# Final RMSNorm and output path: squares and gain folded into the last projection loop, per-token scale applied at PSUM evacuation by two engines over seven banks, output stored in five pieces

A Trainium2 kernel in raw Bass, reviewed for correctness before it was run.

## The reference

~~~python
import math
import jax, jax.numpy as jnp
from jax import lax
import numpy as np
D_MODEL = 2048
BATCH = 1
SEQ = 512
DEPTH = 2
DEC_BATCH = 8
DEC_SEQ = 1
PAST_LEN = 4096
PAGE_SIZE = 128
HEAD_DIM = 128
H_HG = 4
H_ML = 6
H_RT = 6
W_HG = H_HG * HEAD_DIM
W_ML = H_ML * HEAD_DIM
W_RT = H_RT * HEAD_DIM
D_MIX = W_HG + W_ML + W_RT
CONV_W = 4
HG_CHUNK = 16
CHUNK = 64
ROPE_BASE = 10000.0
EPS = 1e-6
COL_SIZES = (W_HG, W_HG, W_HG,
             W_ML, W_ML, W_ML, H_ML, H_ML,
             W_RT, W_RT, W_RT,
             D_MIX)
N_IN = sum(COL_SIZES)
kernel_name = 'hymba_hgrn2_mlstm_retnet_step'
def _rmsnorm(x, g):
    xf = x.astype(jnp.float32)
    y = xf * lax.rsqrt(jnp.mean(xf * xf, axis=-1, keepdims=True) + EPS)
    return (y * g.astype(jnp.float32)).astype(x.dtype)
def _to_heads(x, n_heads):
    b, t, _ = x.shape
    return x.reshape(b, t, n_heads, -1).transpose(0, 2, 1, 3).astype(jnp.float32)
def _to_chunks(x, chunk):
    b, h, t = x.shape[:3]
    x = x.reshape((b, h, t // chunk, chunk) + x.shape[3:])
    return jnp.moveaxis(x, 2, 0)
def _from_chunks(x):
    n, b, h, c = x.shape[:4]
    return jnp.moveaxis(x, 0, 2).reshape((b, h, n * c) + x.shape[4:])
def _head_norm(o, gain, center):
    if center:
        o = o - jnp.mean(o, axis=-1, keepdims=True)
    o = o * lax.rsqrt(jnp.mean(o * o, axis=-1, keepdims=True) + EPS)
    b, h, t, d = o.shape
    return o.transpose(0, 2, 1, 3).reshape(b, t, h * d) * gain.astype(jnp.float32)
def _rope(x, pos):
    half = x.shape[-1] // 2
    inv_freq = ROPE_BASE ** (-jnp.arange(half, dtype=jnp.float32) / half)
    ang = pos[:, None] * inv_freq[None, :]
    cos, sin = jnp.cos(ang), jnp.sin(ang)
    x1, x2 = x[..., :half], x[..., half:]
    return jnp.concatenate([x1 * cos - x2 * sin, x1 * sin + x2 * cos], axis=-1)
def _hgrn2_chunked(q, k, v, log_f, s0):
    t = q.shape[2]
    chunk = math.gcd(t, HG_CHUNK)
    mask = jnp.tril(jnp.ones((chunk, chunk), dtype=bool))
    def body(s, inp):
        qc, kc, vc, gc = inp
        b = jnp.cumsum(gc, axis=2)
        inter = jnp.einsum('bhtk,bhkv->bhtv', qc * jnp.exp(b), s)
        diff = b[:, :, :, None, :] - b[:, :, None, :, :]
        decay = jnp.exp(jnp.where(mask[:, :, None], diff, -jnp.inf))
        a = jnp.einsum('bhtk,bhsk,bhtsk->bhts', qc, kc, decay)
        intra = jnp.einsum('bhts,bhsv->bhtv', a, vc)
        b_last = b[:, :, -1:, :]
        s_new = (jnp.exp(b_last[:, :, 0, :])[..., None] * s
                 + jnp.einsum('bhsk,bhsv->bhkv', kc * jnp.exp(b_last - b), vc))
        return s_new, inter + intra
    s_fin, o = lax.scan(body, s0.astype(jnp.float32),
                        (_to_chunks(q, chunk), _to_chunks(k, chunk),
                         _to_chunks(v, chunk), _to_chunks(log_f, chunk)))
    return _from_chunks(o), s_fin
def _mlstm_chunked(q, k, v, ig, lf, c0, n0, m0):
    t = q.shape[2]
    chunk = math.gcd(t, CHUNK)
    mask = jnp.tril(jnp.ones((chunk, chunk), dtype=bool))
    def body(carry, inp):
        c, n, m = carry
        qc, kc, vc, ic, fc = inp
        b = jnp.cumsum(fc, axis=-1)
        d = jnp.where(mask, b[..., :, None] - b[..., None, :] + ic[..., None, :], -jnp.inf)
        m_inter = b + m[..., None]
        m_t = jnp.maximum(m_inter, jnp.max(d, axis=-1))
        inter_w = jnp.exp(m_inter - m_t)
        sc = jnp.einsum('bhtk,bhsk->bhts', qc, kc) * jnp.exp(d - m_t[..., None])
        num = (inter_w[..., None] * jnp.einsum('bhvk,bhtk->bhtv', c, qc)
               + jnp.einsum('bhts,bhsv->bhtv', sc, vc))
        den = inter_w * jnp.einsum('bhk,bhtk->bht', n, qc) + jnp.sum(sc, axis=-1)
        h = num / jnp.maximum(jnp.abs(den), jnp.exp(-m_t))[..., None]
        b_last = b[..., -1]
        w_s = b_last[..., None] - b + ic
        m_new = jnp.maximum(b_last + m, jnp.max(w_s, axis=-1))
        decay_c = jnp.exp(b_last + m - m_new)
        w_s = jnp.exp(w_s - m_new[..., None])
        c_new = decay_c[..., None, None] * c + jnp.einsum('bhs,bhsv,bhsk->bhvk', w_s, vc, kc)
        n_new = decay_c[..., None] * n + jnp.einsum('bhs,bhsk->bhk', w_s, kc)
        return (c_new, n_new, m_new), h
    (c_f, n_f, m_f), o = lax.scan(
        body, (c0.astype(jnp.float32), n0.astype(jnp.float32), m0.astype(jnp.float32)),
        (_to_chunks(q, chunk), _to_chunks(k, chunk), _to_chunks(v, chunk),
         _to_chunks(ig, chunk), _to_chunks(lf, chunk)))
    return _from_chunks(o), c_f, n_f, m_f
def _retention_chunked(q, k, v, s0):
    t, n_heads = q.shape[2], q.shape[1]
    chunk = math.gcd(t, CHUNK)
    mask = jnp.tril(jnp.ones((chunk, chunk), dtype=bool))
    log_g = jnp.log1p(-(2.0 ** (-5.0 - jnp.arange(n_heads, dtype=jnp.float32))))
    j = jnp.arange(chunk, dtype=jnp.float32)
    inter_d = jnp.exp(log_g[:, None] * (j + 1.0))
    rel = jnp.where(mask, j[:, None] - j[None, :], 0.0)
    intra_d = jnp.where(mask, jnp.exp(log_g[:, None, None] * rel), 0.0)
    state_d = jnp.exp(log_g[:, None] * (chunk - 1.0 - j))
    chunk_d = jnp.exp(log_g * chunk)
    def body(s, inp):
        qc, kc, vc = inp
        inter = inter_d[None, :, :, None] * jnp.einsum('bhtk,bhkv->bhtv', qc, s)
        sc = jnp.einsum('bhtk,bhsk->bhts', qc, kc) * intra_d[None]
        intra = jnp.einsum('bhts,bhsv->bhtv', sc, vc)
        s_new = (chunk_d[None, :, None, None] * s
                 + jnp.einsum('bhsk,bhsv->bhkv', kc * state_d[None, :, :, None], vc))
        return s_new, inter + intra
    s_fin, o = lax.scan(body, s0.astype(jnp.float32),
                        (_to_chunks(q, chunk), _to_chunks(k, chunk), _to_chunks(v, chunk)))
    return _from_chunks(o), s_fin
def _layer(x, c, pos, state, lb, g_norm, w_ada, b_ada, w_in, conv_w, conv_b,
           b_i, b_f, skip, w_gn, w_out):
    hg_s, ml_c, ml_n, ml_m, ml_conv, rt_s = state
    t = x.shape[1]
    mod = jax.nn.silu(c) @ w_ada + b_ada
    shift, scale, gate = jnp.split(mod, 3, axis=-1)
    h = _rmsnorm(x, g_norm) * (1.0 + scale[:, None, :]) + shift[:, None, :]
    cols = jnp.split(h @ w_in, np.cumsum(COL_SIZES)[:-1].tolist(), axis=-1)
    hq, hf, hi, mq, mk, mv, mi, mf, rq, rk, rv, z = cols
    lb_h = lb.reshape(H_HG, 1, HEAD_DIM).astype(jnp.float32)
    a = _to_heads(hf, H_HG)
    log_f = jnp.logaddexp(jnp.log(lb_h), jnp.log1p(-lb_h) + jax.nn.log_sigmoid(a))
    k_hg = (1.0 - lb_h) * jax.nn.sigmoid(-a)
    o_hg, hg_s_new = _hgrn2_chunked(_to_heads(hq, H_HG) * HEAD_DIM ** -0.5, k_hg,
                                    _to_heads(hi, H_HG), log_f, hg_s)
    qk_raw = jnp.concatenate([mq, mk], axis=-1)
    xpad = jnp.concatenate([ml_conv.astype(qk_raw.dtype), qk_raw], axis=1)
    conv = conv_b + sum(xpad[:, j:j + t, :] * conv_w[j] for j in range(CONV_W))
    new_conv = xpad[:, t:, :]
    q_c, k_c = jnp.split(jax.nn.silu(conv), 2, axis=-1)
    ig = (mi + b_i).astype(jnp.float32).transpose(0, 2, 1)
    lf = jax.nn.log_sigmoid((mf + b_f).astype(jnp.float32)).transpose(0, 2, 1)
    o_ml, ml_c_new, ml_n_new, ml_m_new = _mlstm_chunked(
        _to_heads(q_c, H_ML), _to_heads(k_c, H_ML) * HEAD_DIM ** -0.5, _to_heads(mv, H_ML),
        ig, lf, ml_c, ml_n, ml_m)
    q_r = _rope(_to_heads(rq, H_RT), pos)
    k_r = _rope(_to_heads(rk, H_RT), pos) * HEAD_DIM ** -0.5
    o_rt, rt_s_new = _retention_chunked(q_r, k_r, _to_heads(rv, H_RT), rt_s)
    o = jnp.concatenate([
        _head_norm(o_hg, w_gn[:W_HG], False),
        _head_norm(o_ml, w_gn[W_HG:W_HG + W_ML], True) + skip * q_c.astype(jnp.float32),
        _head_norm(o_rt, w_gn[W_HG + W_ML:], True)], axis=-1)
    o = o.astype(x.dtype) * jax.nn.silu(z)
    y = x + gate[:, None, :] * (o @ w_out)
    return y, (hg_s_new, ml_c_new, ml_n_new, ml_m_new, new_conv, rt_s_new)
def setup_inputs(seed: int = 0) -> dict:
    key = jax.random.key(seed)
    ks = jax.random.split(key, 24)
    def nrm(k, shape, s):
        return s * jax.random.normal(k, shape, dtype=jnp.float32)
    return {
        'x_prompt': nrm(ks[0], (BATCH, SEQ, D_MODEL), 1.0),
        'x_sample': nrm(ks[1], (DEC_BATCH, DEC_SEQ, D_MODEL), 1.0),
        'state_hgrn': nrm(ks[2], (DEPTH, DEC_BATCH, H_HG, HEAD_DIM, HEAD_DIM), 0.5),
        'state_mlstm_C': nrm(ks[3], (DEPTH, DEC_BATCH, H_ML, HEAD_DIM, HEAD_DIM), 0.5),
        'state_mlstm_n': nrm(ks[4], (DEPTH, DEC_BATCH, H_ML, HEAD_DIM), 0.5),
        'state_mlstm_m': nrm(ks[5], (DEPTH, DEC_BATCH, H_ML), 1.0),
        'state_mlstm_conv': nrm(ks[6], (DEPTH, DEC_BATCH, CONV_W - 1, 2 * W_ML), 1.0),
        'state_ret': nrm(ks[7], (DEPTH, DEC_BATCH, H_RT, HEAD_DIM, HEAD_DIM), 0.5),
        'c_prompt': nrm(ks[8], (BATCH, D_MODEL), 1.0),
        'c_sample': nrm(ks[9], (DEC_BATCH, D_MODEL), 1.0),
        'g_norm': 1.0 + nrm(ks[10], (DEPTH, D_MODEL), 0.02),
        'w_ada': nrm(ks[11], (DEPTH, D_MODEL, 3 * D_MODEL), 0.5 * D_MODEL ** -0.5),
        'b_ada': nrm(ks[12], (DEPTH, 3 * D_MODEL), 0.02),
        'w_in': nrm(ks[13], (DEPTH, D_MODEL, N_IN), D_MODEL ** -0.5),
        'hgrn_lb': nrm(ks[14], (DEPTH, W_HG), 1.0),
        'mlstm_conv_w': nrm(ks[15], (DEPTH, CONV_W, 2 * W_ML), CONV_W ** -0.5),
        'mlstm_conv_b': nrm(ks[16], (DEPTH, 2 * W_ML), 0.02),
        'mlstm_b_i': nrm(ks[17], (DEPTH, H_ML), 0.1),
        'mlstm_b_f': jnp.linspace(3.0, 6.0, H_ML, dtype=jnp.float32)[None, :] + nrm(ks[18], (DEPTH, H_ML), 0.1),
        'mlstm_skip': 1.0 + nrm(ks[19], (DEPTH, W_ML), 0.02),
        'w_gn': 1.0 + nrm(ks[20], (DEPTH, D_MIX), 0.02),
        'w_out': nrm(ks[21], (DEPTH, D_MIX, D_MODEL), D_MIX ** -0.5),
        'g_final': 1.0 + nrm(ks[22], (D_MODEL,), 0.02),
    }
def reference(x_prompt, x_sample, state_hgrn, state_mlstm_C, state_mlstm_n, state_mlstm_m,
              state_mlstm_conv, state_ret, c_prompt, c_sample, g_norm, w_ada, b_ada, w_in,
              hgrn_lb, mlstm_conv_w, mlstm_conv_b, mlstm_b_i, mlstm_b_f, mlstm_skip, w_gn,
              w_out, g_final):
    f32 = jnp.float32
    lb_cum = jnp.cumsum(jax.nn.softmax(hgrn_lb.astype(f32), axis=0), axis=0)
    lb_all = lb_cum - lb_cum[0:1]
    b_p, t_p = x_prompt.shape[0], x_prompt.shape[1]
    t_s = x_sample.shape[1]
    pos_p = jnp.arange(t_p, dtype=f32)
    pos_s = PAST_LEN + jnp.arange(t_s, dtype=f32)
    init_p = (jnp.zeros((b_p, H_HG, HEAD_DIM, HEAD_DIM), f32),
              jnp.zeros((b_p, H_ML, HEAD_DIM, HEAD_DIM), f32),
              jnp.zeros((b_p, H_ML, HEAD_DIM), f32),
              jnp.zeros((b_p, H_ML), f32),
              jnp.zeros((b_p, CONV_W - 1, 2 * W_ML), x_prompt.dtype),
              jnp.zeros((b_p, H_RT, HEAD_DIM, HEAD_DIM), f32))
    yp, ys = x_prompt, x_sample
    new_p, new_s = [], []
    for l in range(DEPTH):
        lw = (g_norm[l], w_ada[l], b_ada[l], w_in[l], mlstm_conv_w[l], mlstm_conv_b[l],
              mlstm_b_i[l], mlstm_b_f[l], mlstm_skip[l], w_gn[l], w_out[l])
        yp, sp = _layer(yp, c_prompt, pos_p, init_p, lb_all[l], *lw)
        st_l = (state_hgrn[l], state_mlstm_C[l], state_mlstm_n[l], state_mlstm_m[l],
                state_mlstm_conv[l], state_ret[l])
        ys, ss = _layer(ys, c_sample, pos_s, st_l, lb_all[l], *lw)
        new_p.append(sp)
        new_s.append(ss)
    y_prompt = _rmsnorm(yp, g_final)
    y_sample = _rmsnorm(ys, g_final)
    hgrn_p = jnp.stack([s[0] for s in new_p])
    mlstm_C_p = jnp.stack([s[1] for s in new_p])
    mlstm_n_p = jnp.stack([s[2] for s in new_p])
    mlstm_m_p = jnp.stack([s[3] for s in new_p])
    mlstm_conv_p = jnp.stack([s[4] for s in new_p])
    ret_p = jnp.stack([s[5] for s in new_p])
    hgrn_s = jnp.stack([s[0] for s in new_s])
    mlstm_C_s = jnp.stack([s[1] for s in new_s])
    mlstm_n_s = jnp.stack([s[2] for s in new_s])
    mlstm_m_s = jnp.stack([s[3] for s in new_s])
    mlstm_conv_s = jnp.stack([s[4] for s in new_s])
    ret_s = jnp.stack([s[5] for s in new_s])
    return (y_prompt, y_sample, hgrn_p, mlstm_C_p, mlstm_n_p, mlstm_m_p, mlstm_conv_p, ret_p,
            hgrn_s, mlstm_C_s, mlstm_n_s, mlstm_m_s, mlstm_conv_s, ret_s)
_drawn_inputs = setup_inputs
def setup_inputs(seed=0):
    import zlib
    import numpy as np
    out = dict(_drawn_inputs(seed))
    spreads = {}
    factors = {'mlstm_skip': 8.0, 'w_gn': 8.0, 'g_final': 2.826}
    for name, (base, spread) in spreads.items():
        noise = np.random.default_rng([zlib.crc32(name.encode()), seed]).standard_normal(out[name].shape)
        drawn = base * np.exp(spread * noise) if base else spread * noise
        out[name] = __import__('jax').numpy.asarray(drawn.astype(out[name].dtype))
    for name, factor in factors.items():
        out[name] = (out[name] * factor).astype(out[name].dtype)
    return out
~~~

## The kernel before

This version passed the check below.

Parts that the change does not touch are left out, as marked.

~~~python
from contextlib import ExitStack
import numpy as np
import concourse.bass as bass
from concourse import mybir
F32 = mybir.dt.float32
F32R = mybir.dt.float32r
U8 = mybir.dt.uint8
ALU = mybir.AluOpType
ACT = mybir.ActivationFunctionType
P = 128
DEPTH, D, T, NS, HD = 2, 2048, 512, 8, 128
KB = D // P
TOK = T + NS
HALF = TOK // 2
CH = 128
NC = T // CH
H_HG, H_ML, H_RT = 4, 6, 6
NH = H_HG + H_ML + H_RT
W_HG, W_ML, W_RT = H_HG * HD, H_ML * HD, H_RT * HD
COL_HG = (W_HG, 0, 2 * W_HG)
COL_ML = (3 * W_HG, 3 * W_HG + W_ML, 3 * W_HG + 2 * W_ML)
COL_GATES = 3 * W_HG + 3 * W_ML
COL_RT = tuple(COL_GATES + 2 * H_ML + j * W_RT for j in range(3))
COL_Z = COL_GATES + 2 * H_ML + 3 * W_RT
CONV_W = 4
PAD = CONV_W - 1
EPS = 1e-6
SCALE = HD ** -0.5
PAST = 4096
LEVELS = 7
ADA_N = 512
ADA_GROUPS = 3 * D // ADA_N
ADA_K = 2
ADA_PIECES = KB // ADA_K
ADA_SLOTS = 5
ADA_PAIRS = ADA_GROUPS * ADA_PIECES // 2
RAW = 4
LOW_CUT = 4
TILES = 4 * NH + KB
R_GN, R_SKIP, R_CW = 0, NH, NH + H_ML
R_CB = R_CW + CONV_W * 2 * H_ML
R_NORM = R_CB + 2 * H_ML
R_LB = R_NORM + KB
N_PRM = R_LB + DEPTH * H_HG
N_BIAS = 3 * KB + KB
C_ID, C_NEG = 0, 128
C_SUM = 256
C_ONE = C_SUM + 9
C_PAIR = C_ONE + 128
N_CST = C_PAIR + 2
HC_D, HC_IN, HC_ST, HC_CD, HC_G = 0, 128, 640, 641, 645
N_HC = 653
GR = 98
KINDS = ["hg"] * H_HG + ["ml"] * H_ML + ["rt"] * H_RT
BASE = {"hg": 0, "ml": H_HG, "rt": H_HG + H_ML}
COUNT = {"hg": H_HG, "ml": H_ML, "rt": H_RT}
COLS = {"hg": COL_HG, "ml": COL_ML, "rt": COL_RT}
STORES = {"hg": 2, "ml": 9, "rt": 2}
# ... lines 59 to 95 left out
def program(nc, x_prompt, x_sample, st_hg, st_c, st_n, st_m, st_conv, st_rt, c_prompt, c_sample, g_norm,
# ... lines 97 to 99 left out
    with ExitStack() as ctx:
        def sb(name, *shape, dt=F32):
            return ctx.enter_context(nc.sbuf_tensor(name, list(shape), dt))
        def sem(name):
            return ctx.enter_context(nc.semaphore(name))
        pj = ctx.enter_context(nc.psum_tensor("pj", [P, 4, 512], F32))
        mx = ctx.enter_context(nc.psum_tensor("mx", [P, 4, 512], F32))
        cst = sb("cst", P, N_CST)
        lmask = sb("lmask", P, LEVELS * 128, dt=U8)
        with nc.sbuf_tensor("rows", [P, 2 * KB * TOK], F32) as rows_t:
# ... lines 110 to 166 left out
        y_kept = nc.dram_tensor("y_kept", [DEPTH, P, KB * TOK], F32, kind="Internal").ap()
# ... lines 168 to 184 left out
        xt_ready, xt_taken = sem("xt_ready"), sem("xt_taken")
        silu_c, sct_ready, sct_taken = sem("silu_c"), sem("sct_ready"), sem("sct_taken")
        init_done, c_exp, lb_diff, lb_ln = sem("init_done"), sem("c_exp"), sem("lb_diff"), sem("lb_ln")
        lb_log, lb_exp = sem("lb_log"), sem("lb_exp")
        prm_tr, prm_taken = sem("prm_tr"), sem("prm_taken")
        ada_taken, ada_sum, mod_ready = sem("ada_taken"), sem("ada_sum"), sem("mod_ready")
        ms_ready, rs_made = sem("ms_ready"), sem("rs_made")
        sq_ready, sq_used, rs_ready = sem("sq_ready"), sem("sq_used"), sem("rs_ready")
        h_hi, hn_ready, h_ready, hs_ready = sem("h_hi"), sem("hn_ready"), sem("h_ready"), sem("hs_ready")
        taken = sem("taken")
        out_added = sem("out_added")
        head_done = sem("head_done")
        ps = {n: sem("p_" + n) for n in ("score", "tr", "u", "o", "back", "cback",
                                         "conv", "bcast", "ostr")}
        vs = {n: sem("v_" + n) for n in ("qk", "a", "chain", "ss", "ho", "blk", "lev", "pred",
                                         "conv_q", "conv_k", "ls", "lsz", "r", "qd", "osc", "nrow", "kw", "d1", "var")}
        as_ = {n: sem("a_" + n) for n in ("vt", "kt", "sr", "l1", "kk", "cvc", "iw",
                                          "cvo", "dt", "lg", "silu", "lgz", "z", "ct", "rs")}
        gsem = {n: sem("g_" + n) for n in ("proj", "a1", "v1", "a2", "tr", "col", "v2")}
        stored, hist_in, rope_in = sem("stored"), sem("hist_in"), sem("rope_in")
        state_in, nrow_in, hc_in = ([sem(f"{n}{j}") for j in range(2)] for n in ("state_in", "nrow_in", "hc_in"))
        fin_n, fin_t, fin_e, out_st = sem("fin_n"), sem("fin_t"), sem("fin_e"), sem("out_st")
        xrow = rows_t[:, 0:4 * D].rearrange("p (b d) -> p b d", b=4)
        crow, srow, e_row = (rows_t[0:n, (4 + m) * D:(5 + m) * D] for m, n in enumerate((9, NS, 9)))
        yrow, ysrow = xrow, srow
        def scorec(l, kind, i, x):
            before = l * (H_HG * (LEVELS + 1) + H_ML + H_RT)
            if kind == "hg":
                return i * (LEVELS + 1) + (before + x)
            return i + (before + H_HG * (LEVELS + 1) + (H_ML if kind == "rt" else 0) + x)
        def fold(m):
            if m == 0:
                return t3[:, 0:T]
            if m == LEVELS:
                return sm[:, 16:16 + NC]
            return dt[:, T - (T >> (m - 1)):T - (T >> m)]
        def kdec(m):
            return k[:, 0:T] if m == 0 else lev[:, m - 1, :]
        def ada_slot(piece):
            s = piece % ADA_SLOTS
            at = levf[:, 2 * ADA_N * s:2 * ADA_N * (s + 1)] if s < 3 else xv[:, 2 * ADA_N * (s - 3):2 * ADA_N * (s - 2)]
            return at.rearrange("p (k n) -> p k n", k=ADA_K)
        def ada_quarter(pair):
            return pair * 6 // 5
        def head_of(l, h):
            kind = KINDS[h]
            i = h - BASE[kind]
# ... lines 232 to 236 left out
        def _(e):
            def load(t, par, src):
                e.wait_ge(lo_done, t - 1)
                for b in range(2):
                    e.dma_start(raw[:, 2 * par + b, :].rearrange("p (k n) -> p k n", k=KB // 2),
                                src[:, b * KB // 2:(b + 1) * KB // 2, :]).then_inc(raw_in[par], 16)
            e.dma_start(cst[:], cst_d).then_inc(const_in, 16)
            e.dma_start(levf[:, 0:LEVELS * 128], lm_d).then_inc(const_in, 16)
# ... lines 245 to 248 left out
            for l in range(DEPTH):
# ... lines 250 to 255 left out
                for r0, r1, src in (
# ... lines 257 to 261 left out
                        (R_LB, N_PRM, hgrn_lb.rearrange("l (r d) -> (l r) d", d=HD))):
                    e.dma_start(prow[r0:r1, :], src).then_inc(prm_in, 16)
                e.dma_start(brow[0:3 * KB, :], b_ada[l].rearrange("(r d) -> r d", d=HD)).then_inc(prm_in, 16)
                e.dma_start(brow[3 * KB:N_BIAS, :], g_final.rearrange("(r d) -> r d", d=HD)).then_inc(prm_in, 16)
# ... lines 266 to 280 left out
                e.dma_start(gb[0:H_ML, 1:2], b_f[l].rearrange("(h a) -> h a", a=1)).then_inc(gates_in, 16)
                e.dma_start(m6[:], st_m[l].rearrange("b h -> h b"), allow_slow_non_contiguous=True).then_inc(gates_in, 16)
                if l == 0:
                    e.wait_ge(xt_taken, KB)
                    e.wait_ge(sct_taken, 2)
                else:
                    e.wait_ge(out_added, l * KB)
                e.dma_start(y_kept[l], o[:].rearrange("p k t -> p (k t)")).then_inc(y_saved, 16)
                e.dma_start(conv_s[l, :, 0:PAD - 1, :], st_conv[l, :, 1:PAD, :]).then_inc(stored, 16)
# ... lines 290 to 296 left out
                def fetch(h):
# ... lines 298 to 301 left out
                    if kind == "ml":
                        if n:
                            e.wait_ge(as_["cvc"], n)
                        for j in range(2):
                            cs = slice(i * HD + j * W_ML, (i + 1) * HD + j * W_ML)
                            e.dma_start(cvr[:, j, :], st_conv[l, :, :, cs].rearrange("b r d -> (b r) d")).then_inc(hist_in, 16)
                        for s in range(2):
                            e.dma_start(nr2[s:GR:32, g % 2, :], st_n[l, s::2, i, :]).then_inc(nrow_in[g % 2], 16)
                    if kind == "rt":
                        e.dma_start(hc2[:, g % 2, :], hc_d[i]).then_inc(hc_in[g % 2], 16)
                def store(h):
                    kind, i, n, g, _t = head_of(l, h)
                    if h == H_HG:
                        e.dma_start(m_p[l].rearrange("b h -> h b"), g4[:, 3, NC - 1:NC],
                                    allow_slow_non_contiguous=True).then_inc(stored, 16)
                        e.dma_start(m_s[l].rearrange("b h -> h b"), g8[:, 3, :],
                                    allow_slow_non_contiguous=True).then_inc(stored, 16)
                    if kind == "ml":
                        e.wait_ge(as_["cvo"], n + 1)
                        for j in range(2):
                            cs = slice(i * HD + j * W_ML, (i + 1) * HD + j * W_ML)
                            e.dma_start(conv_p[l, 0, :, cs], cvo[0:PAD, j, :]).then_inc(stored, 16)
                            e.dma_start(conv_s[l, :, PAD - 1, cs], cvo[PAD:PAD + NS, j, :]).then_inc(stored, 16)
                    e.wait_ge(vs["ss"], g + 1)
                    e.dma_start(state[kind][1][l, :, i].rearrange("b k v -> k b v"), ss2[:, g % 2]).then_inc(stored, 16)
                    if kind == "ml":
# ... lines 328 to 330 left out
                        e.dma_start(n_p[l, 0, i:i + 1].rearrange("h d -> d h"), st[:, NC - 1, HD:HD + 1],
                                    allow_slow_non_contiguous=True).then_inc(stored, 16)
                        e.wait_ge(as_["ct"], n + 1)
                        e.dma_start(c_p[l, 0, i], ct[:]).then_inc(stored, 16)
# ... lines 335 to 362 left out
                def y_load(n):
                    if n >= 4:
                        e.wait_ge(out_added, l * KB + n - 3)
                    e.dma_start(y_tile(n)[:], y_kept[l, :, n * TOK:(n + 1) * TOK]).then_inc(y_in[n % 4], 16)
                def ada_load(piece):
                    if piece >= ADA_SLOTS:
                        e.wait_ge(ada_used, ADA_GROUPS * ADA_PIECES + piece - ADA_SLOTS + 1)
                    n, s = divmod(piece, ADA_PIECES)
                    e.dma_start(ada_slot(piece), w_ada[1].rearrange("(k p) n -> p k n", p=P)
                                [:, ADA_K * s:ADA_K * (s + 1), n * ADA_N:(n + 1) * ADA_N]).then_inc(adb_in[piece % ADA_SLOTS], 16)
                for n in range(3):
                    y_load(n)
                loaded = 0
                for n in range(2, KB):
                    load(t + n, n % 2, wo[:, :, n * P:(n + 1) * P])
                    if n + 1 < KB:
                        y_load(n + 1)
                    if l == 0:
                        used = 2 * sum(ada_quarter(p) < 4 * n - 6 for p in range(ADA_PAIRS))
                        for piece in range(loaded, min(used + ADA_SLOTS, 2 * ADA_PAIRS)):
                            ada_load(piece)
                            loaded = piece + 1
                for piece in range(loaded if l == 0 else 2 * ADA_PAIRS, 2 * ADA_PAIRS):
                    ada_load(piece)
            e.wait_ge(fin_e, KB + 4)
            e.dma_start(y_p[0].rearrange("(b p) d -> p b d", p=P), yrow).then_inc(out_st, 16)
            e.dma_start(y_s.rearrange("b t d -> (b t) d"), ysrow).then_inc(out_st, 16)
            e.wait_ge(out_st, 32)
            e.wait_ge(stored, 16 * (stores_before(DEPTH * NH) - 1))
        @block.gpsimd
        def _(e):
            def low(t, par):
                e.wait_ge(hi_done, t + 1)
                w = raw[:, 2 * par:2 * par + 2, :].rearrange("p a b -> p (a b)")
                for c in range(LOW_CUT):
                    cs = slice(c * KB * P // LOW_CUT, (c + 1) * KB * P // LOW_CUT)
                    last = e.tensor_tensor(wlo[:, par, cs], w[:, cs], whi[:, par, cs].bitcast(F32), ALU.subtract)
                last.then_inc(lo_done, 1)
            def low_o(l, kb):
                e.wait_ge(o_hi, l * KB + kb + 1)
                e.tensor_tensor(hl[:, kb, :], o[:, kb, :], hh[:, kb, :].bitcast(F32), ALU.subtract).then_inc(o_lo, 1)
            for l in range(DEPTH):
                for j in range(2):
                    low(l * TILES + j, j)
                for i in range(0, NH):
                    for j in range(2, 6):
                        low(i * 4 + (l * TILES + j), j % 2)
                for kb in range(KB):
                    low_o(l, kb)
# ... lines 412 to 414 left out
        def _(e):
            def quarter(par, part, ready=None, l=0, parts=4):
                for kb in range(KB // parts * part, KB // parts * (part + 1)):
                    if ready is not None:
                        e.wait_ge(ready, l * KB + kb + 1)
                    for m, (w, x) in enumerate(((whi, hh), (whi, hl), (wlo, hh))):
# ... lines 421 to 424 left out
                return last
            def tr(out, src, n):
                return e.transpose(out, src, cst[0:n, C_ID:C_ID + n])
            def turn(out, src, n):
                return e.matmul(out, src, cst[0:n, C_ID:C_ID + n], start=True, stop=True)
            e.wait_ge(const_in, 32)
# ... lines 431 to 445 left out
            e.wait_ge(sct_taken, 2)
            def norm(n):
                for kb in range(KB):
                    e.wait_ge(sq_ready, n * KB + kb + 1)
# ... lines 450 to 453 left out
            for l in range(DEPTH):
                t0 = l * TILES
                if l:
                    e.wait_ge(out_added, l * KB)
                e.wait_ge(prm_in, (l + 1) * 128)
                tr(mx[:, 1, 0:N_PRM], prow[0:N_PRM, :], N_PRM)
                tr(mx[:, 1, 128:128 + N_BIAS], brow[0:N_BIAS, :], N_BIAS).then_inc(prm_tr, 1)
                def ada_columns(n, at, bank, before):
                    e.wait_ge(ada_taken, before + n + 1)
# ... lines 463 to 514 left out
                def gates():
# ... lines 516 to 535 left out
                        e.matmul(mx[:, 3, 64:64 + H_ML * NS], cst[0:H_ML, C_ONE:C_ONE + 128],
                                 lev[0:H_ML, 5, 64:64 + H_ML * NS], start=True, stop=True).then_inc(gsem["tr"], 1)
                        e.wait_ge(gsem["col"], l + 1)
                bcast = {}
                def hooks_of(h):
# ... lines 541 to 558 left out
                        def rows():
# ... lines 560 to 567 left out
                            if h + 1 < NH and KINDS[h + 1] == "ml":
                                e.wait_ge(hist_in, 32 * (l * H_ML + h + 2 - H_HG))
                                for j in range(2):
                                    last = tr(mx[:, 3, 384 + 24 * j:384 + 24 * j + 24], cvr[:, j, :], NS * PAD)
                            last.then_inc(ps["tr"], 1)
                        def scores():
                            e.wait_ge(vs["qk"], g + 1)
# ... lines 575 to 636 left out
                        def ml_os():
# ... lines 638 to 640 left out
                            last.then_inc(ps["ostr"], 1)
                            tr(mx[:, 3, 128:256], st[:, NC - 1, 0:HD], P).then_inc(ps["cback"], 1)
                        def back():
                            if kind == "ml":
                                e.wait_ge(as_["ct"], n + 1)
                            e.wait_ge(vs["ho"], g + 1)
                            for c in range(NC):
                                tr(mx[:, 2, c * CH:(c + 1) * CH], ho[:, c, :], P)
                            tr(mx[:, 3, 0:GR], hos[0:GR, :], GR).then_inc(ps["back"], 1)
                        def ml_first():
                            for j, row in enumerate((r6, iw6)):
# ... lines 652 to 679 left out
                def out_part(n, part):
                    if part == 0:
                        e.wait_ge(lo_done, t0 + 4 * NH + n + 1)
                        if n >= 2:
                            e.wait_ge(out_added, l * KB + n - 1)
                        else:
                            e.wait_ge(taken, (l + 1) * NH * 4 + n + 1)
                    last = quarter(n % 2, part, o_lo if n == 0 else None, l)
                    if part == 3:
                        last.then_inc(tile_done, 1)
                for part in range(3):
                    for n in range(2):
                        out_part(n, part)
                        if (n, part) == (0, 1):
                            late[5][0]()
                e.wait_ge(head_done, (l + 1) * NH + 1)
                for n in range(KB):
                    for part in range(0 if n > 1 else 3, 4):
                        out_part(n, part)
                        if l == 0:
                            for pair in range(ADA_PAIRS):
                                if ada_quarter(pair) == (4 * n + part - 6 if n > 1 else n):
                                    ada_pair(pair)
                if l == 0:
                    ada_columns(ADA_GROUPS - 1, (qd, dt), 2, ADA_GROUPS)
            e.wait_ge(out_added, DEPTH * KB)
            norm(DEPTH)
            for b in range(4):
                for m in range(4):
                    i = 4 * b + m
                    e.wait_ge(fin_n, 4 * m + 4 if b == 0 else KB)
                    if i >= 4:
                        e.wait_ge(fin_e, i - 3)
                    for c in range(4):
                        last = tr(pj[:, i % 4, c * P:(c + 1) * P], o[:, 4 * m + c, b * P:(b + 1) * P], P)
                    last.then_inc(fin_t, 1)
            e.wait_ge(rs_ready, 1)
            for kb in range(KB):
                last = tr(mx[0:NS, kb // 4, (kb % 4) * P:(kb % 4 + 1) * P], o[:, kb, T:TOK], P)
            last.then_inc(fin_t, 1)
        @block.scalar
        def _(e):
            def act(out, in_, func, **kw):
                return e.activation(out, in_, func, **kw)
            e.preload_act_table_set("natural_log_exp_and_others")
            e.wait_ge(x_in, 64)
            act(e_row, crow, ACT.Exp, scale=-1.0).then_inc(c_exp, 1)
            e.drain().then_inc(taken, 2)
            e.wait_ge(sct_ready, 1)
            e.wait_ge(init_done, 1)
            act(sct[:, :, 0:9], mx[:, 2, 0:9 * KB].rearrange("p (k s) -> p k s", s=9), ACT.Copy).then_inc(sct_taken, 1)
            e.wait_ge(sct_ready, 2)
            act(o[:, :, T:TOK], mx[:, 3, 0:NS * KB].rearrange("p (k s) -> p k s", s=NS), ACT.Copy).then_inc(sct_taken, 1)
            for kb in range(KB):
                e.wait_ge(xt_ready, kb + 1)
                act(o[:, kb, 0:T], pj[:, kb % 4, :], ACT.Copy).then_inc(xt_taken, 1)
            def high(t, half, par, used=True):
                e.wait_ge(raw_in[par], half * 32)
                if used:
                    e.wait_ge(tile_done, t - 1)
                act(whi[:, par, :], raw[:, 2 * par:2 * par + 2, :].rearrange("p a b -> p (a b)"), ACT.Copy).then_inc(hi_done, 1)
            def high_o(l, kb):
                act(hh[:, kb, :], o[:, kb, :], ACT.Copy).then_inc(o_hi, 1)
            def norm(n):
                for kb in range(KB):
                    if n * KB + kb >= 2:
# ... lines 746 to 749 left out
                e.drain()
                act(t3[:], t3[:], ACT.Exp, scale=-0.5).then_inc(rs_made, 1)
            for l in range(DEPTH):
                e.wait_ge(prm_tr, l + 1)
                act(prm[:], mx[:, 1, 0:N_PRM], ACT.Copy).then_inc(prm_taken, 1)
                act(bia[:], mx[:, 1, 128:128 + N_BIAS], ACT.Copy).then_inc(prm_taken, 1)
                def ada_take(n, at, banks, before):
                    e.wait_ge(ada_used, (before + n + 1) * ADA_PIECES)
                    if n >= 2:
                        e.wait_ge(ada_sum, before + n - 1)
                    act(at[n % 2][:, 0:512], banks[:, n % 2, :], ACT.Copy).then_inc(ada_taken, 1)
                for n in range(0 if l else ADA_GROUPS):
                    ada_take(n, (t1, t2), pj, 0)
                e.wait_ge(mod_ready, l + 1)
                if l:
                    e.wait_ge(lb_diff, 1)
                    act(lbc[:, 2, :], lbc[:, 2, :], ACT.Exp, scale=-1.0)
                    e.drain()
                    act(lbc[:, 2, :], lbc[:, 2, :], ACT.Ln, bias=1.0).then_inc(lb_ln, 1)
                    e.wait_ge(lb_log, 1)
                    act(lbv[:], lbc[:, 0:2, :], ACT.Exp).then_inc(lb_exp, 1)
                norm(l)
                for j in range(2):
# ... lines 773 to 776 left out
                def gates():
# ... lines 778 to 787 left out
                        e.drain()
                        act(t3[0:H_ML, :], t3[0:H_ML, :], ACT.Ln, bias=1.0).then_inc(gsem["a1"], 1)
                        e.wait_ge(gsem["v1"], l + 1)
                        act(iw6, iw6, ACT.Exp)
# ... lines 792 to 794 left out
                        act(g8[:, 0:2, :], g8[:, 4:6, :], ACT.Exp)
                        act(g8[:, 2, :], g8[:, 3, :], ACT.Exp, scale=-1.0).then_inc(gsem["a2"], 1)
                def head(h):
                        kind, i, n, g, t0 = head_of(l, h)
                        hc = hc2[:, g % 2]
                        def take(j, dst, off, scale=1.0, swapped=None):
                            t = t0 + j
                            e.wait_ge(tile_done, t + 1)
# ... lines 803 to 811 left out
                        def rows(scaled):
                            e.wait_ge(ps["tr"], g + 1)
                            act(sr[0:GR], mx[0:GR, 3, 0:3 * HD].rearrange("p (j d) -> p j d", j=3), ACT.Copy).then_inc(as_["sr"], 1)
                            if h + 1 < NH and KINDS[h + 1] == "ml":
                                act(cvc[:], mx[:, 3, 384:432].rearrange("p (j r) -> p j r", j=2), ACT.Copy).then_inc(as_["cvc"], 1)
                            act(vt[:, :, 0:HD], mx[:, 1, :].rearrange("p (c d) -> p c d", c=NC), ACT.Copy).then_inc(as_["vt"], 1)
                            if scaled == "ml":
                                for c in range(NC):
# ... lines 820 to 823 left out
                            last.then_inc(as_["kt"], 1)
                        def log1p_exp(dst, src):
                            act(dst, src, ACT.Abs)
                            e.drain()
                            act(dst, dst, ACT.Exp, scale=-1.0)
                            e.drain()
                            return act(dst, dst, ACT.Ln, bias=1.0)
                        def silu(dst, src, name, count):
                            e.wait_ge(vs[name], n + 1)
                            log1p_exp(dst, src).then_inc(as_["lg"], 1)
                            e.wait_ge(vs["ls"], count)
                            act(dst, dst, ACT.Exp).then_inc(as_["silu"], 1)
                        if kind == "rt":
                            take(0, x0, PAD, swapped=t3)
# ... lines 838 to 841 left out
                        elif kind == "ml":
                            take(0, x0, PAD)
                            e.wait_ge(ps["bcast"], n + 1)
                            act(iw, mx[:, 1, :], ACT.Copy).then_inc(as_["iw"], 1)
                            e.wait_ge(vs["r"], n + 1)
                            act(dt[:], dt[:], ACT.Exp).then_inc(as_["dt"], 1)
                            silu(t3[:], t1[:], "conv_q", 2 * n + 1)
                            take(1, x1, PAD)
                            e.wait_ge(ps["conv"], n + 1)
                            e.wait_ge(stored, 16 * stores_before(g))
                            act(cvo[:], mx[0:PAD + NS, 2, 0:2 * HD].rearrange("p (j d) -> p j d", j=2), ACT.Copy).then_inc(as_["cvo"], 1)
                            silu(t4[:], t2[:], "conv_k", 2 * n + 2)
                            take(2, v, 0)
                            rows("ml")
                        else:
# ... lines 857 to 862 left out
                            if g:
                                e.wait_ge(ps["back"], g)
                            act(k[:], t4[:], ACT.Exp, bias=lbc[:, 1, i:i + 1]).then_inc(as_["kk"], 1)
                            take(1, x1, PAD, SCALE)
                            take(2, v, 0)
# ... lines 868 to 873 left out
                        e.drain()
                        log1p_exp(zw[:], z[:]).then_inc(as_["lgz"], 1)
                        if h + 1 == NH:
                            for kb in range(4, 10):
                                high_o(l, kb)
                        if kind == "ml":
                            e.wait_ge(ps["cback"], n + 1)
                            e.wait_ge(stored, 16 * stores_before(g))
                            act(ct[:], mx[:, 3, 128:256], ACT.Copy).then_inc(as_["ct"], 1)
                        e.wait_ge(vs["lsz"], g + 1)
                        act(zw[:], zw[:], ACT.Exp).then_inc(as_["z"], 1)
                        e.wait_ge(vs["var"], g + 1)
                        act(rstd[:], bag[:, :, 1], ACT.Ln)
                        e.drain()
                        act(rstd[:], rstd[:], ACT.Exp, scale=-0.5).then_inc(as_["rs"], 1)
                for h in range(NH):
                    if h == H_HG:
                        gates()
                    head(h)
                for kb in range(10, KB - 1):
                    high_o(l, kb)
                e.wait_ge(head_done, (l + 1) * NH + 1)
                high_o(l, KB - 1)
                for n in range(2, KB + 2):
                    if n < KB:
                        t = l * TILES + 4 * NH + n
                        high(t, t // 2 + 1, n % 2)
                    if l == 0:
                        for j in range(ADA_GROUPS):
                            if (ada_quarter(4 * j + 3) + 6) // 4 == n - 1:
                                ada_take(j, (qd, dt), mx, ADA_GROUPS)
            e.wait_ge(out_added, DEPTH * KB)
            norm(DEPTH)
            for i in range(16):
                e.wait_ge(fin_t, i + 1)
                act(yrow[:, i // 4, (i % 4) * 512:(i % 4 + 1) * 512], pj[:, i % 4, :], ACT.Copy).then_inc(fin_e, 1)
            e.wait_ge(fin_t, 17)
            for b in range(4):
                act(ysrow[:, b * 512:(b + 1) * 512], mx[0:NS, b, :], ACT.Copy).then_inc(fin_e, 1)
        @block.vector
        def _(e):
            def tt(out, a_, b_, op):
                return e.tensor_tensor(out, a_, b_, op)
            def ts(out, a_, s1, s2, op0, op1=None):
                return e.tensor_scalar(out, a_, s1, s2, op0, op1) if op1 is not None else e.tensor_scalar(out, a_, s1, None, op0)
            def stt(out, a_, s, b_, op0, op1):
                return e.scalar_tensor_tensor(out=out, in0=a_, scalar=s, in1=b_, op0=op0, op1=op1)
            def bc(ap, axis, n):
                return ap.unsqueeze(axis).broadcast_to([*ap.shape[:axis], n, *ap.shape[axis:]])
            def absolute(out, a_):
                return stt(out, a_, -1.0, a_, ALU.mult, ALU.max)
            def chunk_sums(out, a_, r):
                for c in range(NC):
                    cs = slice(c * CH, (c + 1) * CH)
                    e.tensor_tensor_scan(out[:, cs], ones[r, :], a_[:, cs], 0.0, ALU.mult, ALU.add)
            M, A_, S_, MAX, MIN = ALU.mult, ALU.add, ALU.subtract, ALU.max, ALU.min
            e.memset(sct[:], 0.0)
            e.memset(x0[:, 0:PAD], 0.0)
            e.memset(x1[:, 0:PAD], 0.0)
            e.memset(g4[:], 0.0)
# ... lines 934 to 937 left out
            e.drain().then_inc(init_done, 1)
            e.sem_inc(head_done, 1)
            e.wait_ge(c_exp, 1)
            ts(e_row, e_row, 1.0, None, A_)
            e.drain()
            e.reciprocal(e_row, e_row)
# ... lines 944 to 946 left out
            ts(lmask[:], levf[:, 0:LEVELS * 128], 0.5, None, ALU.is_gt)
            def norm(n, last=False):
                e.wait_ge(sq_used, (n + 1) * KB)
                for b in range(2):
# ... lines 951 to 953 left out
            for l in range(DEPTH):
# ... lines 955 to 957 left out
                e.drain()
                stt(ag[:], mod[:, KB:2 * KB, :], 1.0, bc(prm[:, R_NORM:R_NORM + KB], 2, 9), A_, M).then_inc(mod_ready, 1)
                lb0, lb1 = prm[:, R_LB:R_LB + H_HG], prm[:, R_LB + H_HG:R_LB + 2 * H_HG]
                if l == 0:
# ... lines 962 to 989 left out
                for kb in range(KB + 1):
                    if kb < KB:
                        stt((t1, t2)[kb % 2][:, 0:T], o[:, kb, 0:T], ag[:, kb, 0:1], t3[:, 0:T], M, M).then_inc(hn_ready, 1)
                    if kb:
                        e.wait_ge(h_hi, l * KB + kb)
# ... lines 995 to 998 left out
                def gates():
                        G = slice(0, H_ML)
# ... lines 1001 to 1031 left out
                        e.drain().then_inc(gsem["v2"], 1)
                        e.wait_ge(gsem["tr"], l + 1)
                        e.tensor_copy(gcol[:, :, 0:3, :].rearrange("p h w c -> p w c h"),
                                      mx[:, 1, 0:96].rearrange("p (w c x) -> p w c x", w=3, x=8)[:, :, :, 0:H_ML])
# ... lines 1036 to 1042 left out
                for h in range(NH):
# ... lines 1044 to 1047 left out
                        gain = prm[:, R_GN + h:R_GN + h + 1]
                        def log_sigmoid(dst, src, name):
                            stt(dst, src, 0.0, dst, MIN, S_)
                            e.drain().then_inc(vs[name], 1)
                        def blocks(src, dst):
                            tt(dst.rearrange("p (s d) -> p s d", s=2), bc(src, 1, 2), bc(pair, 2, HD), M)
                        def rope(j, dst):
# ... lines 1055 to 1263 left out
                        if kind == "ml":
                            e.wait_ge(as_["ct"], n + 1)
                            ts(t2[:], q[:], prm[:, R_SKIP + i:R_SKIP + i + 1], None, M)
                            e.drain()
                            stt(t2[:, 0:T], mx[:, 2, :], gain, t2[:, 0:T], M, A_)
                            stt(by_pair(t2[:, T:TOK]), ho_s, gain, by_pair(t2[:, T:TOK]), M, A_)
                            e.drain()
                            tt(dst, t2[:], z[:], M)
                        else:
                            stt(dst[:, 0:T], mx[:, 2, :], gain, z[:, 0:T], M, M)
                            stt(by_pair(dst[:, T:TOK]), ho_s, gain, by_pair(z[:, T:TOK]), M, M)
                        e.drain().then_inc(head_done, 1)
                for n in range(KB):
                    e.wait_ge(y_in[n % 4], (l * (KB // 4) + n // 4 + 1) * 16)
                    e.wait_ge(tile_done, l * TILES + 4 * NH + n + 1)
                    gt, yt = mod[:, 2 * KB + n, :], y_tile(n)
                    p0, p1 = pj[:, 2 * (n % 2), 0:HALF], pj[:, 2 * (n % 2) + 1, 0:HALF]
                    stt(o[:, n, 0:HALF], p0, gt[:, 0:1], yt[:, 0:HALF], M, A_)
                    stt(o[:, n, HALF:T], p1[:, 0:T - HALF], gt[:, 0:1], yt[:, HALF:T], M, A_)
                    tt(sm[:, 0:NS], p1[:, T - HALF:HALF], gt[:, 1:9], M)
                    e.drain()
                    tt(o[:, n, T:TOK], yt[:, T:TOK], sm[:, 0:NS], A_)
                    e.drain().then_inc(out_added, 1)
            norm(DEPTH)
            e.drain().then_inc(rs_ready, 1)
            for kb in range(KB):
                stt(o[:, kb, :], o[:, kb, :], bia[:, 3 * KB + kb:3 * KB + kb + 1], t3[:], M, M).then_inc(fin_n, 1)
_IN = ["x_prompt", "x_sample", "state_hgrn", "state_mlstm_C", "state_mlstm_n", "state_mlstm_m", "state_mlstm_conv",
       "state_ret", "c_prompt", "c_sample", "g_norm", "w_ada", "b_ada", "w_in", "hgrn_lb", "mlstm_conv_w",
       "mlstm_conv_b", "mlstm_b_i", "mlstm_b_f", "mlstm_skip", "w_gn", "w_out", "g_final"]
def _states(b):
    return [(DEPTH, b, H_HG, HD, HD), (DEPTH, b, H_ML, HD, HD), (DEPTH, b, H_ML, HD), (DEPTH, b, H_ML),
            (DEPTH, b, PAD, 2 * W_ML), (DEPTH, b, H_RT, HD, HD)]
_OUT = [(1, T, D), (NS, 1, D)] + _states(1) + _states(NS)
def kernel(**inputs):
    import concourse.bacc as bacc
    from concourse.bass_utils import run_bass_kernel_spmd as run
    nc = bacc.Bacc("TRN2", target_bir_lowering=False, num_devices=1, dynamic_dma_scratch_size=1024)
    arrays, args = {}, []
    given = [(n, np.ascontiguousarray(inputs[n])) for n in _IN] + list(zip(("cst", "hc", "rope", "lm"), constants()))
    for name, arr in given:
        arrays["in_" + name] = arr
        args.append(nc.dram_tensor("in_" + name, arr.shape, mybir.dt.from_np(arr.dtype), kind="ExternalInput").ap())
    for i, shape in enumerate(_OUT):
        args.append(nc.dram_tensor(f"out_{i}", shape, F32, kind="ExternalOutput").ap())
    program(nc, *args)
    r = run(nc, [arrays], core_ids=[0])
    return tuple(r.results[0][f"out_{i}"] for i in range(len(_OUT)))
~~~

## The change

The change shortens the tail after the last layer. As each output block is finished, VectorE adds its squares into `zw` and multiplies the block by `g_final`, so TensorE can begin transposing before the last block is ready. Five one-column matmuls against `ones` give the per-token sums of squares with tokens on partitions, and the reciprocal root becomes a per-partition scale applied while PSUM is copied out. ScalarE and VectorE share the twenty evacuations, and each 128-row block of the result is stored as soon as it is complete.

~~~diff
--- before.py
+++ after.py
@@ -202,12 +202,24 @@
                                           "cvo", "dt", "lg", "silu", "lgz", "z", "ct", "rs")}
         gsem = {n: sem("g_" + n) for n in ("proj", "a1", "v1", "a2", "tr", "col", "v2")}
         stored, hist_in, rope_in = sem("stored"), sem("hist_in"), sem("rope_in")
         state_in, nrow_in, hc_in = ([sem(f"{n}{j}") for j in range(2)] for n in ("state_in", "nrow_in", "hc_in"))
-        fin_n, fin_t, fin_e, out_st = sem("fin_n"), sem("fin_t"), sem("fin_e"), sem("out_st")
+        fin_n, fin_t, out_st = sem("fin_n"), sem("fin_t"), sem("out_st")
+        fin_acc, fin_sum, fin_ms, fin_rs = sem("fin_acc"), sem("fin_sum"), sem("fin_ms"), sem("fin_rs")
+        fin_act, fin_dve = sem("fin_act"), sem("fin_dve")
         xrow = rows_t[:, 0:4 * D].rearrange("p (b d) -> p b d", b=4)
         crow, srow, e_row = (rows_t[0:n, (4 + m) * D:(5 + m) * D] for m, n in enumerate((9, NS, 9)))
         yrow, ysrow = xrow, srow
+        FIN = [(0, m) for m in range(4)] + [(4, m) for m in range(4)] + [(b, m) for b in range(1, 4) for m in range(4)]
+        def fin_bank(i):
+            return (mx[:, 0], mx[:, 1], pj[:, 0], pj[:, 1], mx[:, 2], pj[:, 2], pj[:, 3])[i % 7]
+        def fin_out(i):
+            b, m = FIN[i]
+            return ysrow[:, m * 512:(m + 1) * 512] if b == 4 else yrow[:, b, m * 512:(m + 1) * 512]
+        def fin_rows(i):
+            return slice(0, NS if FIN[i][0] == 4 else P)
+        def fin_freed(e, i):
+            e.wait_ge(fin_dve if i % 2 else fin_act, i // 2 + 1)
         def scorec(l, kind, i, x):
             before = l * (H_HG * (LEVELS + 1) + H_ML + H_RT)
             if kind == "hg":
                 return i * (LEVELS + 1) + (before + x)
@@ -383,12 +395,17 @@
                             ada_load(piece)
                             loaded = piece + 1
                 for piece in range(loaded if l == 0 else 2 * ADA_PAIRS, 2 * ADA_PAIRS):
                     ada_load(piece)
-            e.wait_ge(fin_e, KB + 4)
-            e.dma_start(y_p[0].rearrange("(b p) d -> p b d", p=P), yrow).then_inc(out_st, 16)
-            e.dma_start(y_s.rearrange("b t d -> (b t) d"), ysrow).then_inc(out_st, 16)
-            e.wait_ge(out_st, 32)
+            for b in (0, 4, 1, 2, 3):
+                last = FIN.index((b, 3))
+                fin_freed(e, last - 1)
+                fin_freed(e, last)
+                if b == 4:
+                    e.dma_start(y_s.rearrange("b t d -> (b t) d"), ysrow).then_inc(out_st, 16)
+                else:
+                    e.dma_start(y_p[0, b * P:(b + 1) * P, :], yrow[:, b, :]).then_inc(out_st, 16)
+            e.wait_ge(out_st, 80)
             e.wait_ge(stored, 16 * (stores_before(DEPTH * NH) - 1))
         @block.gpsimd
         def _(e):
             def low(t, par):
@@ -701,23 +718,29 @@
                                 if ada_quarter(pair) == (4 * n + part - 6 if n > 1 else n):
                                     ada_pair(pair)
                 if l == 0:
                     ada_columns(ADA_GROUPS - 1, (qd, dt), 2, ADA_GROUPS)
+            def turned(i):
+                b, m = FIN[i]
+                e.wait_ge(fin_n, 4 * m + 4)
+                if i >= 7:
+                    fin_freed(e, i - 7)
+                n = NS if b == 4 else P
+                for c in range(4):
+                    src = o[:, 4 * m + c, T:TOK] if b == 4 else o[:, 4 * m + c, b * P:(b + 1) * P]
+                    last = tr(fin_bank(i)[0:n, c * P:(c + 1) * P], src, P)
+                last.then_inc(fin_t, 1)
+            for i in range(3):
+                if i == 2:
+                    e.wait_ge(out_added, DEPTH * KB - 1)
+                turned(i)
+            e.wait_ge(fin_acc, 1)
+            for b in range(4):
+                e.matmul(mx[:, 3, b:b + 1], zw[:, b * P:(b + 1) * P], ones[:, 0:1], start=True, stop=True)
+            e.matmul(mx[0:NS, 3, 4:5], zw[:, T:TOK], ones[:, 0:1], start=True, stop=True).then_inc(fin_sum, 1)
             e.wait_ge(out_added, DEPTH * KB)
-            norm(DEPTH)
-            for b in range(4):
-                for m in range(4):
-                    i = 4 * b + m
-                    e.wait_ge(fin_n, 4 * m + 4 if b == 0 else KB)
-                    if i >= 4:
-                        e.wait_ge(fin_e, i - 3)
-                    for c in range(4):
-                        last = tr(pj[:, i % 4, c * P:(c + 1) * P], o[:, 4 * m + c, b * P:(b + 1) * P], P)
-                    last.then_inc(fin_t, 1)
-            e.wait_ge(rs_ready, 1)
-            for kb in range(KB):
-                last = tr(mx[0:NS, kb // 4, (kb % 4) * P:(kb % 4 + 1) * P], o[:, kb, T:TOK], P)
-            last.then_inc(fin_t, 1)
+            for i in range(3, len(FIN)):
+                turned(i)
         @block.scalar
         def _(e):
             def act(out, in_, func, **kw):
                 return e.activation(out, in_, func, **kw)
@@ -901,16 +924,19 @@
                     if l == 0:
                         for j in range(ADA_GROUPS):
                             if (ada_quarter(4 * j + 3) + 6) // 4 == n - 1:
                                 ada_take(j, (qd, dt), mx, ADA_GROUPS)
-            e.wait_ge(out_added, DEPTH * KB)
-            norm(DEPTH)
-            for i in range(16):
+            e.wait_ge(fin_ms, 1)
+            for r, cs in ((slice(0, P), slice(0, 4)), (slice(0, NS), slice(4, 5))):
+                act(sm[r, cs], sm[r, cs], ACT.Ln)
+                e.drain()
+                last = act(sm[r, cs], sm[r, cs], ACT.Exp, scale=-0.5)
+                e.drain()
+            last.then_inc(fin_rs, 1)
+            for i in range(0, len(FIN), 2):
+                b, r = FIN[i][0], fin_rows(i)
                 e.wait_ge(fin_t, i + 1)
-                act(yrow[:, i // 4, (i % 4) * 512:(i % 4 + 1) * 512], pj[:, i % 4, :], ACT.Copy).then_inc(fin_e, 1)
-            e.wait_ge(fin_t, 17)
-            for b in range(4):
-                act(ysrow[:, b * 512:(b + 1) * 512], mx[0:NS, b, :], ACT.Copy).then_inc(fin_e, 1)
+                act(fin_out(i), fin_bank(i)[r], ACT.Copy, scale=sm[r, b:b + 1]).then_inc(fin_act, 1)
         @block.vector
         def _(e):
             def tt(out, a_, b_, op):
                 return e.tensor_tensor(out, a_, b_, op)
@@ -1283,12 +1309,27 @@
                     tt(sm[:, 0:NS], p1[:, T - HALF:HALF], gt[:, 1:9], M)
                     e.drain()
                     tt(o[:, n, T:TOK], yt[:, T:TOK], sm[:, 0:NS], A_)
                     e.drain().then_inc(out_added, 1)
-            norm(DEPTH)
-            e.drain().then_inc(rs_ready, 1)
-            for kb in range(KB):
-                stt(o[:, kb, :], o[:, kb, :], bia[:, 3 * KB + kb:3 * KB + kb + 1], t3[:], M, M).then_inc(fin_n, 1)
+                    if l == DEPTH - 1:
+                        tt(zw[:] if n == 0 else z[:], o[:, n, :], o[:, n, :], M)
+                        e.drain()
+                        if n:
+                            tt(zw[:], zw[:], z[:], A_)
+                            e.drain()
+                        if n == KB - 1:
+                            e.sem_inc(fin_acc, 1)
+                        ts(o[:, n, :], o[:, n, :], bia[:, 3 * KB + n:3 * KB + n + 1], None, M)
+                        e.drain().then_inc(fin_n, 1)
+            e.wait_ge(fin_sum, 1)
+            for r, cs in ((slice(0, P), slice(0, 4)), (slice(0, NS), slice(4, 5))):
+                ts(sm[r, cs], mx[r, 3, cs], 1.0 / D, EPS, M, A_)
+            e.drain().then_inc(fin_ms, 1)
+            e.wait_ge(fin_rs, 1)
+            for i in range(1, len(FIN), 2):
+                b, r = FIN[i][0], fin_rows(i)
+                e.wait_ge(fin_t, i + 1)
+                ts(fin_out(i), fin_bank(i)[r], sm[r, b:b + 1], None, M).then_inc(fin_dve, 1)
 _IN = ["x_prompt", "x_sample", "state_hgrn", "state_mlstm_C", "state_mlstm_n", "state_mlstm_m", "state_mlstm_conv",
        "state_ret", "c_prompt", "c_sample", "g_norm", "w_ada", "b_ada", "w_in", "hgrn_lb", "mlstm_conv_w",
        "mlstm_conv_b", "mlstm_b_i", "mlstm_b_f", "mlstm_skip", "w_gn", "w_out", "g_final"]
 def _states(b):
~~~

## The check

The check is the build for the chip, then a run in the instruction-level simulator with its race detector on. The run must end, and the outputs must be finite and agree with the reference within bounds. The ways it can end:

A. it passes
B. a data race: two accesses to the same memory (SBUF, PSUM or DRAM) that nothing orders, a PSUM bank conflict among them
C. a semaphore race: a wait that different increments can meet, or an increment or clear that is not ordered with a wait and can change what the wait sees
D. deadlock or hang: instructions wait on each other for ever, whether the build finds the cycle, the simulator stops, or the run times out
E. NaN or inf turns up in an output or on the way
F. wrong values: finite, but they differ from the reference by more than the check allows
G. a read of memory that was never written or still holds another tile's data, or an access out of bounds
H. the build refuses the kernel: no space, an operand or instruction that the hardware rules do not allow, or a check of the builder such as low-precision accumulation
I. the chip stops the program with an error

## The review, before the run

**Work buffers `z` and `zw` (least visible).** The tail now writes both from VectorE at n = 0..15 of layer 1. ScalarE last writes `zw` in the final head with `.then_inc(as_["z"], 1)`. VectorE needs that result before its last product, so its own later writes are ordered. TensorE does not read either until the sums. The open question is `y_tile(n)`, whose definition is left out: if one of its four buffers were `z` or `zw`, a `y_load` would race. The second use of `ada_take` avoids `(t1, t2)` for `(qd, dt)`, which suggests the y tiles sit in the t buffers.

**`fin_acc`.** It is raised by a bare `e.sem_inc`, not by an engine instruction. The preceding line is `e.drain()` after `tt(zw[:], zw[:], z[:], A_)`, so the accumulator has landed. The Trainium skill's PSUM page warns about increments on sequencer instructions without such a drain; here the drain is present.

**In-place gain on `o[:, n, :]`.** `out_added` fires before the block is squared and scaled. Its remaining waiters in layer 1 only free PSUM or y tiles. The old `norm(DEPTH)` readers are gone from all three engines. Transposes wait `fin_n >= 4*m+4`, raised on the drain after the scaling: 16 increments, largest wait 16. Squares are taken before the gain, as the reference requires.

**PSUM before the ring wraps.**
- i = 0, 1 use mx0 and mx1, last read before the final `head_done`. The transposes wait on later VectorE work.
- i = 2 uses pj0. `out_added >= 31` proves that n = 14, the last even tile (pj0/pj1), is consumed. Tile 15 is then still being read in pj2/pj3, which are other banks.
- i = 3..6 follow `out_added >= 32`.
- mx3 holds only the five sums. Each has `start=True`. By the skill's PSUM page that clears bits over the bank, not data, so columns 0..3 survive.

**PSUM after the wrap.** From i = 7, `fin_freed(e, i - 7)` waits for `(i - 7) // 2 + 1` on the right engine's semaphore. Even i gives `fin_act` 1..10, odd i gives `fin_dve` 1..10, and each has one incrementer. Neighbouring i never share a bank, so the two readers and TensorE stay apart.

**Deadlock.** All tile 15 matmuls are issued before `turned(0)`. The chain is `fin_acc`, `fin_sum`, `fin_ms`, `fin_rs`, then the evacuations. TensorE first needs an evacuation at i = 7, after `fin_sum`. No cycle.

**`sm`.** Its old use in columns 0..7 ends with a drain. VectorE writes [128, 0:4] and [8, 4:5] and drains into `fin_ms`. ScalarE drains after each Ln and Exp, and the last Exp itself carries `fin_rs`, so both parts are complete at `fin_rs`. Every row later read as a scale has been written.

**`yrow` and `ysrow`.** They reuse the `rows` space, whose size equals two [KB, TOK] tensors, apparently `hh` and `hl`. Writes come after `fin_sum`, which follows every projection matmul in TensorE order. VectorE's new writes come after `fin_rs`, hence after the same point.

**Stores.** Last indices are 3, 7, 11, 15 and 19. Waiting on `last - 1` and `last` covers both engines' pieces. Five DMAs give 80, matching `out_st`. The regions are disjoint.

**Shapes and operands.** `zw[:, b*P:(b+1)*P]` against `ones[:, 0:1]` yields [128, 1]; the sample case yields [8, 1]. `ones` must have 128 rows and be fp32. Its use as `ones[r, :]` in the scans points that way, though its allocation is not shown. Here VectorE takes at most one PSUM operand per instruction. A net five extra semaphores should fit.

**Numerics.** fp32 throughout, with the same mean, epsilon and Ln/Exp root. The order in which the squares are summed changes.

The place that deserves least trust is the reuse of `z`/`zw` against the hidden `y_tile`.

Chances: A 82, B 6, C 1, D 2, E 1, F 3, G 2, H 3, I 0.

Forecast: A.

## The result

The version passed the check. It also gave the right result on a Trainium2 chip.

## Which parts matter

Each of these was run through the same check:

- the change without its part at lines 1287 to 1290 (from `norm(DEPTH)`) of the kernel before: deadlocked ("DeadlockException: Deadlock detected! / simulate(): machine quiescent with 24 timeline(s) still parked — deadlock: /   core 0 I-1418: parked on SemWait { wait: SyncWait { sync_type: semaphore, id: 221, ant_name: Some("fin_act"), wait_mode: sem_ge_imm, wait_value: Some(2), wait_reg: None }, receive_overhead_ns: 0 }")

## Why

**The run that decides something.** The check was run with only the VectorE part (old lines 1287 to 1290) put back, and it deadlocked. In that mix VectorE leaves its last projection loop and enters `norm(DEPTH)`, whose first line is `e.wait_ge(sq_used, (n + 1) * KB)`, that is 48. The change has removed `norm(DEPTH)` from TensorE and ScalarE. What raises `sq_used` is left out, but its partner on TensorE appears to be that removed call.

In code order, `fin_n` would be raised only after VectorE's `norm(DEPTH)`. TensorE's `turned(0)` waits for `fin_n` of 4, and ScalarE waits at `e.wait_ge(fin_ms, 1)`, which the old part never raises. ScalarE raises `fin_act` only after that. The store queue's first new wait is `fin_freed(e, 2)`, which is `fin_act` of 2, the value in the message. The message therefore shows the end of the chain. The three compute engines have to change together, and in the full version they do.

**No cycle in the full version.** VectorE raises `fin_n` and `fin_acc` inside its loop with no wait on the new tail. TensorE needs an evacuation only from i = 7, and `fin_sum` is raised after i = 2. Then `fin_ms`, `fin_rs` and the evacuations follow. Twenty pieces give ten increments each to `fin_act` and `fin_dve`. The last store waits for 10 of each, and five stores give the 80 that `out_st` asks for.

**Early use of `pj[:, 0]`.** `turned(2)` covers blocks 8 to 11 and would start at `fin_n` of 12, while bank pj0 still serves tile 14. The line `e.wait_ge(out_added, DEPTH * KB - 1)` closes this: 31 is 16 from layer 0 plus 15, so tile 14 is consumed, and tile 15 lives in pj2 and pj3. Without that wait the transpose could overwrite unread projection results (not run).

**The ring of seven banks.** Seven is odd, so the engine that reads a bank alternates from one round to the next. `fin_freed(e, i - 7)` takes the parity from the earlier index, which names the engine that really read the bank. Taking it from i would wait on the wrong engine (not run).

**`zw` and `z`.** ScalarE's last head work precedes `high_o(l, KB - 1)` in its queue. The low part `o_lo` waits for that, and part 3 of tile 0 takes `o_lo` for its last blocks. VectorE's first `tt(zw[:] ...)` follows `tile_done` of that tile. Between trips each write is followed by `e.drain()`, and `e.sem_inc(fin_acc, 1)` stands after such a drain; an increment carried by the drain itself, as for `fin_n`, is the form to copy.

**Sums and scale.** The five one-column matmuls share bank mx3 with `start=True`. The Trainium skill, "PSUM — Partial Sum Buffer", says such a start clears bits and leaves data, so earlier columns survive. The sample column is written on eight rows, and the code reads it on eight rows only. Squares are taken before the gain, so the mean is that of the ungained row. Moving the row scale to evacuation leaves the order of the multiplications as it was, the gain first and then the row scale.

**Not settled.** The definitions of `y_tile`, `ones` and the buffers over `rows_t` are left out. The pass shows that no race was reported there. None of the slips named above was run, and no run isolates the `out_added` wait or the ring.

## On a chip

The version was also run on a Trainium2 chip and gave the right result, so the gap left by the simulator is partly closed by that run. What stays open is timing: the same page of the Trainium skill, "PSUM — Partial Sum Buffer", says that engines meeting in one bank and quadrant can spoil data. The ordering read from the code, not the number of chip runs, which is not stated, is the ground for expecting the result to repeat.

## The review in hindsight

The forecast was right. Two of the steps it rests on are the count at i = 2, "`out_added >= 31` proves that n = 14, the last even tile (pj0/pj1), is consumed", which no run isolates, and the walk from `fin_acc` to the evacuations that found no cycle. The added run agrees with that walk, since removing VectorE's share stops the chain the review listed.

Two arguments were looser than the code allows. "Neighbouring i never share a bank, so the two readers and TensorE stay apart" is not enough by itself. Pieces i and i + 7 do share a bank and are read by different engines, and what separates them is `fin_freed(e, i - 7)`, which the review had quoted just before, followed by `fin_t`. For `zw`, it relied on VectorE needing ScalarE's result before its last product; the visible chain through `o_lo` and `tile_done` closes the same gap more firmly. The doubt about `y_tile` could not be closed from the lines printed.

## What to carry to other kernels

When a closing phase is rewritten across several engines, list every new semaphore with its one producer and every old one that loses its producer; leaving one engine on the old protocol deadlocked here. The semaphore named in a deadlock message may be the far end of the chain, so walk back from it in code order to the engine that stopped first. When a PSUM bank is reused before a loop has finished, check that the wait counts the last reader of that bank, as the Trainium skill's page "PSUM — Partial Sum Buffer" asks for guarding by bank.
